# A change to a kernel

A Trainium2 kernel in Tile. Each change is traced through the code before it is run; then its result is given, and at the end why.

## The inputs

From the reference program:

~~~python
D_MODEL = 1024
BATCH = 1
SEQ = 512
DEPTH = 2
GRID_W = 64
CTX_LEN = 256
FOUR_GROUPS = 4
FOUR_GROUP_W = D_MODEL // 16
FOUR_WIDTH = FOUR_GROUPS * FOUR_GROUP_W
RET_HEADS = 4
RET_HEAD_DIM = (3 * D_MODEL // 8) // 4
RET_WIDTH = RET_HEADS * RET_HEAD_DIM
NA_HEADS = 6
NA_HEAD_DIM = (3 * D_MODEL // 8) // 6
NA_WIDTH = NA_HEADS * NA_HEAD_DIM
PROJ_WIDTH = FOUR_WIDTH + 4 * RET_WIDTH + 3 * NA_WIDTH
SPLIT_IDX = (FOUR_WIDTH,
             FOUR_WIDTH + RET_WIDTH,
             FOUR_WIDTH + 2 * RET_WIDTH,
             FOUR_WIDTH + 3 * RET_WIDTH,
             FOUR_WIDTH + 4 * RET_WIDTH,
             FOUR_WIDTH + 4 * RET_WIDTH + NA_WIDTH,
             FOUR_WIDTH + 4 * RET_WIDTH + 2 * NA_WIDTH)
RET_CHUNK = 128
NA_WIN_ROWS = 8
NA_WIN_COLS = 16
NA_QBLOCK_COLS = 16
NA_KBLOCK_COLS = NA_QBLOCK_COLS + NA_WIN_COLS
D_FF = ((8 * D_MODEL // 3 + 255) // 256) * 256
ROPE_BASE = 10000.0
NORM_EPS = 1e-6
NEG_INF = -1e30
_drawn_inputs = setup_inputs
def setup_inputs(seed: int = 0) -> dict:
    key = jax.random.key(seed)
    ks = jax.random.split(key, 20)
    nrm = lambda k, shape, s: jax.random.normal(k, shape, jnp.float32) * s
    gamma0 = 1.0 - 2.0 ** (-5.0 - np.arange(RET_HEADS))
    logit0 = jnp.asarray(np.log(gamma0 / (1.0 - gamma0)).astype(np.float32))
    return {
        "x": nrm(ks[0], (BATCH, SEQ, D_MODEL), 1.0),
        "c": nrm(ks[1], (BATCH, D_MODEL), 1.0),
        "ctx": nrm(ks[2], (BATCH, CTX_LEN, D_MODEL), 1.0),
        "c_ctx": nrm(ks[3], (D_MODEL,), 1.0),
        "w_ada": nrm(ks[4], (DEPTH, D_MODEL, 6 * D_MODEL), 0.5 * D_MODEL ** -0.5),
        "b_ada": nrm(ks[5], (DEPTH, 6 * D_MODEL), 0.01),
        "g_mix": 1.0 + nrm(ks[6], (DEPTH, D_MODEL), 0.05),
        "w_in": nrm(ks[7], (DEPTH, D_MODEL, PROJ_WIDTH), D_MODEL ** -0.5),
        "ret_decay_logit": logit0[None, None, :] + nrm(ks[8], (DEPTH, 2, RET_HEADS), 0.1),
        "ret_norm_g": 1.0 + nrm(ks[9], (DEPTH, RET_WIDTH), 0.05),
        "w_four": nrm(ks[10], (DEPTH, FOUR_WIDTH, FOUR_WIDTH), FOUR_WIDTH ** -0.5),
        "na_rpb": nrm(ks[11], (DEPTH, NA_HEADS, 2 * NA_WIN_ROWS - 1, 2 * NA_WIN_COLS - 1), 0.1),
        "w_out": nrm(ks[12], (DEPTH, D_MODEL, D_MODEL), D_MODEL ** -0.5),
        "g_ffn": 1.0 + nrm(ks[13], (DEPTH, D_MODEL), 0.05),
        "w1": nrm(ks[14], (DEPTH, D_MODEL, D_FF), D_MODEL ** -0.5),
        "w3": nrm(ks[15], (DEPTH, D_MODEL, D_FF), D_MODEL ** -0.5),
        "w2": nrm(ks[16], (DEPTH, D_FF, D_MODEL), D_FF ** -0.5),
        "g_final": 1.0 + nrm(ks[17], (D_MODEL,), 0.05),
    }
def setup_inputs(seed=0):
    import zlib
    import numpy as np
    out = dict(_drawn_inputs(seed))
    spreads = {}
    factors = {'b_ada': 3.607, 'g_mix': 2.967, 'ret_norm_g': 6.584, 'na_rpb': 8.0, 'g_ffn': 6.245}
    for name, (base, spread) in spreads.items():
        noise = np.random.default_rng([zlib.crc32(name.encode()), seed]).standard_normal(out[name].shape)
        drawn = base * np.exp(spread * noise) if base else spread * noise
        out[name] = jnp.asarray(drawn.astype(out[name].dtype))
    for name, factor in factors.items():
        out[name] = (out[name] * factor).astype(out[name].dtype)
    return out
~~~

## The kernel

This version passes the check below. Parts that the changes do not touch are left out, as marked.

~~~python
from contextlib import ExitStack
import concourse.bass as bass
import concourse.tile as tile
from concourse import mybir
from concourse._compat import with_exitstack
F32 = mybir.dt.float32
F32R = mybir.dt.float32r
AF = mybir.ActivationFunctionType
OP = mybir.AluOpType
P = 128
D = 1024
NK = 8
NLAT = 512
NCTX = 256
NTOK = NLAT + NCTX
NFF = 22
DEPTH = 2
EPS = 1e-6
KSCALE = 96 ** -0.5
LAT = (0, NLAT)
CTX = (NLAT, NCTX)
HALF_A = (0, 256)
HALF_B = (256, 256)
FFN_PARTS = ((0, 8), (8, 8), (16, 6))
NCOL = 0.4219
# ... lines 26 to 31 stand in the diff
        self.raw_bufs, self.bufs = raw_bufs, bufs
# ... lines 33 to 38 stand in the diff
    def issue(self):
# ... lines 40 to 51 stand in the diff
            self.n_dma += 1
    def split(self):
        k = self.k
        j = self.n_split
        key, ap, callback = self.units[j]
        self.issue()
        if j not in self.raw:
            self.flush()
        raw = self.raw.pop(j)
        if callback is not None:
            self.pending.append((callback, raw))
        else:
            n = ap.shape[-1]
# ... lines 65 to 71 stand in the diff
        self.n_split += 1
        self.issue()
    def pump(self):
        while self.n_split < len(self.units) and self.live < self.bufs:
            self.split()
    def flush(self):
        now, self.pending = self.pending, []
        for callback, raw in now:
            callback(raw)
        del now
        self.issue()
    def get(self, key):
        self.flush()
        self.pump()
        return self.parts.pop(self.index[key])
    def done(self):
        self.live -= 1
        self.pump()
def merge(*gens):
    live = [[g, total, 0.0] for g, total in gens]
    while live:
        e = min(live, key=lambda e: e[2] / e[1])
        try:
            e[2] += next(e[0])
        except StopIteration:
            live.remove(e)
def chain(*gens):
    for g in gens:
        yield from g
def run(*gens):
    for g in gens:
        for _ in g:
            pass
class Kern:
    def __init__(self, ctx, tc, a, out, dbg=None):
        self.ctx, self.tc, self.a, self.out, self.dbg = ctx, tc, a, out, dbg
        self.nc = tc.nc
        self.pool = ctx.enter_context(tc.tile_pool(name="sb", bufs=1))
        self.psum = ctx.enter_context(tc.tile_pool(name="ps", bufs=8, space=bass.MemoryType.PSUM))
        self.dram = ctx.enter_context(tc.tile_pool(name="dr", bufs=1, space=bass.MemoryType.DRAM))
        self.n = 0
        self.tabs = {}
    def table(self, key, ap):
        t = self.pool.tile([P, ap.shape[-1]], F32, tag="tab", bufs=2, name=self.nm("tab"))
        self.nc.sync.dma_start(t, ap)
        self.tabs[key] = t
    def nm(self, s):
        self.n += 1
        return f"{s}_{self.n}"
    def act(self, dt=F32, cols=NTOK, name="a"):
        return self.pool.tile([P, cols], dt, tag="a", bufs=self.NA, name=self.nm(name))
    def tmp(self, dt=F32, cols=512, name="t"):
        return self.pool.tile([P, cols], dt, tag="t", bufs=self.NT, name=self.nm(name))
    def small(self, cols, name="s"):
        return self.pool.tile([P, cols], F32, tag="s", bufs=6, name=self.nm(name))
    def ps(self, name="p"):
        return self.psum.tile([P, 512], F32, tag="p", bufs=8, name=self.nm(name))
    def const(self, shape, name, dt=F32):
        return self.pool.tile(shape, dt, tag=name, bufs=1, name=name)
# ... lines 131 to 145 left out
        self.cst = self.const([P, C_END], "cst")
# ... lines 147 to 180 left out
    def ada_unit(self, *q):
        self.w.add(("ada",) + q, self.a["w_ada"][q], callback=lambda raw: self.ada(raw, *q))
    def ada(self, raw, layer, part, half, u):
# ... lines 184 to 186 left out
        ps = self.ada_ps
# ... lines 188 to 200 left out
        if layer == 0 and part < 2:
            if half == 0:
                self.ada_t = self.ps("adat")
            pt = self.ada_t
# ... lines 205 to 213 left out
        dram, got = self.ada_dram, self.ada_in
# ... lines 215 to 225 left out
    def ada_sum(self, layer, part, m, groups=True):
# ... lines 227 to 235 left out
        if part in (1, 4):
# ... lines 237 to 242 left out
    def sumsq(self, x, m, acc, st):
        nc = self.nc
        c0, n = st
        if m == 0:
            nc.scalar.activation(acc[:, :n], x[m][:, c0 : c0 + n], AF.Square)
        else:
            sq = self.tmp(name="sq")
            nc.scalar.activation(sq[:, :n], x[m][:, c0 : c0 + n], AF.Square)
            nc.vector.tensor_add(acc[:, :n], acc[:, :n], sq[:, :n])
    def rstd(self, acc, n):
        nc = self.nc
        ps = self.ps("ssq")
        nc.tensor.matmul(ps[:, :n], self.ones, acc[:, :n], start=True, stop=True)
        rs = self.tmp(name="rstd")
        nc.scalar.activation(rs[:, :n], ps[:, :n], AF.Sqrt, bias=self.eps, scale=1.0 / D)
        nc.vector.reciprocal(rs[:, :n], rs[:, :n])
        return rs
    def modulate(self, x, rs, st, layer, f, h):
        nc = self.nc
        c0, n = st
        s = 1 if c0 >= NLAT else 0
        sl = slice(c0, c0 + n)
        ts = {}
        for i in range(NK + 1):
            if i < NK:
                t = ts[i] = self.tmp(name="hn")
                nc.vector.tensor_mul(t[:, :n], x[i][:, sl], rs[:, :n])
                nc.scalar.activation(
# ... lines 271 to 274 left out
                    scale=self.gs[:, layer, f, s, i : i + 1],
                )
            if i > 0:
                t = ts.pop(i - 1)
                hi, lo = h[0][i - 1][:, sl], h[1][i - 1][:, sl]
                if i % 2 == 0:
                    nc.scalar.copy(hi, t[:, :n])
                    nc.vector.tensor_sub(lo, t[:, :n], hi.bitcast(F32))
                else:
                    nc.vector.tensor_copy(hi, t[:, :n])
                    nc.gpsimd.tensor_sub(lo, t[:, :n], hi.bitcast(F32))
                yield 0
    def norm(self, x, acc, st, layer, f, h):
        rs = self.rstd(acc, st[1])
        yield 0
        yield from self.modulate(x, rs, st, layer, f, h)
    def new_h(self):
        return [[self.act(F32R, name=f"h{p}") for _ in range(NK)] for p in range(2)]
    def proj(self, key, h, streams, evac):
        wh, wl = self.w.get(key)
        for st in streams:
            c0, n = st
            ps = self.ps("proj")
            for k in range(NK):
                c = slice(P * k, P * k + P)
                self.mm3(
                    ps[:, :n],
                    (wh[:, c], wl[:, c]),
                    (h[0][k][:, c0 : c0 + n], h[1][k][:, c0 : c0 + n]),
                    k == 0,
                    k == NK - 1,
                )
                yield 3 * n * NCOL
            if st is streams[-1]:
                self.w.done()
            evac(st, ps)
# ... lines 311 to 316 stand in the diff
                if g == 0:
                    held.append(self.w.get(key))
                wh, wl = held[u]
                for j in range(2):
                    k = 2 * u + j
                    c = slice(384 * j, 384 * j + 384)
                    for t in tiles:
                        ts = slice(P * t, P * t + P)
                        self.mm3(
# ... lines 326 to 336 stand in the diff
                i, c = t // 2, 384 * (t % 2)
                self.split_ps(out[0][i][:, c : c + 384], out[1][i][:, c : c + 384], ps[t][:, :384])
    def evac_split(self, dst):
        def f(st, ps):
            c0, n = st
            self.split_ps(dst[0][:, c0 : c0 + n], dst[1][:, c0 : c0 + n], ps[:, :n])
        return f
    def evac_rope(self, dst, tab):
        nc = self.nc
        def f(st, ps):
            c0, n = st
            if c0 >= NLAT:
                self.split_ps(dst[0][:, c0 : c0 + n], dst[1][:, c0 : c0 + n], ps[:, :n])
                return
            q, sw = self.tmp(name="rq"), self.tmp(name="rsw")
# ... lines 352 to 387 stand in the diff
            v.scalar_tensor_tensor(o, p, KSCALE, s, op0=OP.mult, op1=OP.mult)
        o3 = out.rearrange("p (c r) -> p c r", r=8)
        p3 = ps.rearrange("p (c r) -> p c r", r=8)
        if t == 0:
            go(o3, p3, st[:, S_E:S_CC].rearrange("p (r c) -> p c r", c=64))
        elif t < 4:
            s3 = st[:, S_T:S_E].rearrange("p (r c) -> p c r", c=96)
            go(o3[:, 8:64], p3[:, 8:64], s3[:, 48 - 16 * t + 0 : 104 - 16 * t])
            go(o3[:, 0:8], p3[:, 0:8], s3[:, 104 - 16 * t : 112 - 16 * t])
        else:
            r0 = 2 * (5 - t)
            go(o3, p3, st[:, S_CX:S_END].rearrange("p (r c) -> p c r", c=64)[:, :, r0 : r0 + 8])
# ... lines 400 to 405 stand in the diff
        def score(it):
            kind, t = it
            ps = self.ps("rs")
            a, hi, lo = self.tmp(name="ra"), self.tmp(F32R, name="rah"), self.tmp(F32R, name="ral")
            if kind == "lat":
                ks = slice(P * t, P * t + P)
                self.mm3(ps, (k[0][0:96, ks], k[1][0:96, ks]), (q[0][0:96, :512], q[1][0:96, :512]), True, True)
                self.decay_mul(a, ps, st, t)
                cost = 3 * 512 * NCOL
            else:
                for m in range(2):
                    ks = slice(512 + P * m, 640 + P * m)
                    self.mm3(
                        ps[:, 256 * m : 256 * m + 256],
                        (k[0][0:96, ks], k[1][0:96, ks]),
# ... lines 421 to 424 left out
                for m in range(2):
                    s0 = S_CC + P * (1 - m)
                    nc.vector.scalar_tensor_tensor(
                        a[:, 256 * m : 256 * m + 256],
                        ps[:, 256 * m : 256 * m + 256],
                        KSCALE,
                        st[:, s0 : s0 + 256],
                        op0=OP.mult,
                        op1=OP.mult,
# ... lines 434 to 440 stand in the diff
            kind, t = it
            hi, lo = done.pop(it)
            def vt(i):
                c = 384 * (i % 2) + 96 * h
                return tuple(v[p][i // 2][:, c : c + 96] for p in range(2))
            if kind == "lat":
# ... lines 447 to 449 left out
                self.mm3(ps[0:96, :], vt(t), (hi, lo), t == 0, t == 5)
                cost = 3 * 512 * NCOL
                if t == 5:
                    self.put_o(o, h, ps, LAT)
            else:
                ps = self.ps("rav")
                for m in range(2):
                    c = slice(256 * m, 256 * m + 256)
                    self.mm3(ps[0:96, :256], vt(4 + m), (hi[:, c], lo[:, c]), m == 0, m == 1)
                cost = 6 * 256 * NCOL
                self.put_o(o, h, ps, CTX)
            return cost
        lag = 2
        for i in range(len(items) + lag):
# ... lines 464 to 475 stand in the diff
        if h < 3:
            nc.scalar.copy(o[h][0:96, c0 : c0 + n], ps[0:96, :n])
        else:
            for c in range(3):
                nc.scalar.copy(o[c][96:128, c0 : c0 + n], ps[32 * c : 32 * c + 32, :n])
    def readout(self, layer, o, gate, y, streams):
        nc = self.nc
        w = sum(n for _, n in streams)
        sq = [self.act(name="osq") for _ in range(3)]
# ... lines 485 to 491 left out
        yield 2500
        blk = self.cst[:, C_BLK : C_BLK + P]
        for c in range(3):
            for c0, n in streams:
                ps = self.ps("oss")
                sl = slice(c0, c0 + n)
                nc.tensor.matmul(ps[:, :n], blk, sq[c][:, sl], start=True, stop=True)
                nc.scalar.activation(sq[c][:, sl], ps[:, :n], AF.Sqrt, bias=self.eps, scale=1.0 / 96)
                nc.vector.reciprocal(sq[c][:, sl], sq[c][:, sl])
                yield 4 * n * NCOL
            g = self.vec[:, V_RETG + 3 * layer + c : V_RETG + 3 * layer + c + 1]
            nc.vector.scalar_tensor_tensor(y[c][:, :w], o[c][:, :w], g, gate[c][:, :w], op0=OP.mult, op1=OP.mult)
            nc.gpsimd.tensor_mul(y[c][:, :w], y[c][:, :w], sq[c][:, :w])
    def na_evac_q(self, dst, dst3):
        nc = self.nc
        def put(hi, lo, p):
            nc.scalar.activation(hi, p, AF.Copy, scale=0.125)
            nc.vector.scalar_tensor_tensor(lo, p, 0.125, hi.bitcast(F32), op0=OP.mult, op1=OP.subtract)
        def f(st, ps):
            c0, n = st
            put(dst[0][:, c0 : c0 + n], dst[1][:, c0 : c0 + n], ps[:, :n])
            if c0 == 0:
                p = ps.rearrange("p (a b) -> p a b", b=64)[:, 0:8:7, :]
                put(*(d.rearrange("p (a b) -> p a b", b=64) for d in dst3), p)
        return f
    def na_head(self, layer, h, q, q3, k, v, y, with_ctx):
# ... lines 518 to 520 left out
        tab = self.tabs.pop(("rpb", h))
        if h < 5:
            self.table(("rpb", h + 1), self.a["rpb"][layer, h + 1])
        zero = tab[:, 128:384]
        items = list(range(5 if with_ctx else 4))
        pt = [self.pool.tile([P, 2048], F32R, tag="pt", bufs=2, name=self.nm("pt")) for _ in range(2)]
# ... lines 527 to 530 left out
        def kr(c0, n):
            return tuple(x[r, c0 : c0 + n] for x in k)
        def soft(ps, bias, c0, n, e, d):
            s = self.small(4, "sm")
            src, dst = ps[:, c0 : c0 + n], e[:, c0 : c0 + n]
            if len(bias.shape) == 3:
                b = bias.shape[2]
                src, out = (x.rearrange("p (a b) -> p a b", b=b) for x in (src, dst))
# ... lines 539 to 632 left out
        if with_ctx:
            yield values(4)
    def four_tables(self, raw):
        nc = self.nc
        out = []
        for c in range(2):
            ps = self.ps("m")
            w = raw[:, 256 * c : 256 * c + 256]
            nc.tensor.matmul(ps[:, 0:256], raw[:, 512:640], w, start=True, stop=True)
            nc.tensor.matmul(ps[:, 256:512], raw[:, 640:768], w, start=True, stop=True)
            t = (self.act(F32R, 512, "mh"), self.act(F32R, 512, "ml"))
            self.split_ps(t[0], t[1], ps)
            out.append(t)
        return out
    def fourier(self, layer, wf, u, y, with_ctx):
        nc = self.nc
        m = self.four_tables(wf)
        yield 1700
        nt = 6 if with_ctx else 4
        pr = []
        for t in range(nt):
# ... lines 654 to 659 left out
            pr.append(p)
            yield 6 * 512 * NCOL
        psl = [self.ps("fy") for _ in range(2)]
        for t in range(4):
            th, tl = self.w.get(("dft", layer, t))
            for j in range(2):
                for s in range(2):
# ... lines 667 to 674 left out
                    yield 3 * 512 * NCOL
            self.w.done()
        for j in range(2):
            nc.scalar.copy(y[j][:, 0:512], psl[j])
        if with_ctx:
            th, tl = self.w.get(("dft", layer, 4))
            for j in range(2):
# ... lines 682 to 687 left out
                            (pr[4 + t][0][:, c], pr[4 + t][1][:, c]),
                            (th[:, ms], tl[:, ms]),
                            t == 0 and s == 0,
                            t == 1 and s == 1,
                        )
# ... lines 693 to 705 stand in the diff
                    (w[0][:, c], w[1][:, c]),
                    (src[0][k][:, c0 : c0 + n], src[1][k][:, c0 : c0 + n]),
# ... lines 708 to 721 stand in the diff
                    one(w, m, st)
                self.w.done()
            else:
# ... lines 725 to 730 stand in the diff
            self.w.done()
            for _ in range(1 if i == 0 else 3):
                next(norm, None)
        if norm:
            run(norm)
def build(tc, a, out, ctx, dbg=None, opts=None):
# ... lines 737 to 739 left out
    nc = tc.nc
    ctx.enter_context(tc.manual_schedule())
    k.constants()
    w = k.w = WeightStream(k, opts["RAW"], opts["WB"])
    for q in [(0, part, half, u) for part in (0, 1) for half in (0, 1) for u in range(4)]:
# ... lines 745 to 751 stand in the diff
            add("rv", u)
        for c in range(3):
            add("rq", c)
            add("rk", c)
        for c in range(3):
            add("rg", c)
        for u in range(4):
            add("nv", u)
        for c in range(3):
            add("nq", c)
            add("nk", c)
        for c in range(2):
            add("f", c)
        for t in range(5 - lat_only):
            add("dft", t, ap=a["dft"][t])
        for m in range(NK):
            add("out", m)
        n_mix = len(main)
        for f0, nf in FFN_PARTS:
            for f in range(f0, f0 + nf):
                add("w1", f, ap=a["w1"][layer, f])
                add("w3", f, ap=a["w3"][layer, f])
# ... lines 774 to 791 stand in the diff
    x = [k.act(name="x") for _ in range(NK)]
    def load_x(st):
        sl = slice(st[0], st[0] + st[1])
        for m in range(NK):
            nc.sync.dma_start(x[m][:, sl], a["x"][:, m, sl])
    acc = {}
    def first_norm(st):
        acc[st] = k.tmp(name="acc")
        for m in range(NK):
# ... lines 801 to 822 stand in the diff
        full = (LAT, CTX)
# ... lines 824 to 831 stand in the diff
        k3 = [k.act(F32R, name="k3") for _ in range(2)]
        o = [k.act(name="o") for _ in range(3)]
        qk = {}
        def ret_proj(c):
            tab = k.tabs.pop(("rope", c))
            if c < 2:
                k.table(("rope", c + 1), a["rope"][c + 1])
            q = [k.act(F32R, name="rq") for _ in range(2)]
            kk = [k.act(F32R, name="rk") for _ in range(2)]
            yield from k.proj(("rq", layer, c), h, qs, k.evac_rope(q, tab))
            yield from k.proj(("rk", layer, c), h, full, k.evac_rope(kk, tab))
            for p in range(2):
                for dst, src, n in ((q3, q, wt), (k3, kk, NTOK)):
                    nc.sync.dma_start(
                        dst[p][32 * c : 32 * c + 32, :n].bitcast(F32), src[p][96:128, :n].bitcast(F32)
                    )
            qk[c] = (q, kk)
        def ret_att(hd):
            q, kk = qk.pop(hd) if hd < 3 else (q3, k3)
            yield from k.ret_head(layer, hd, q, kk, rv, o, delta, wc)
# ... lines 852 to 858 stand in the diff
        def ret_gate(c):
            def ev(st, ps):
                c0, n = st
                nc.scalar.activation(gate[c][:, c0 : c0 + n], ps[:, :n], AF.Silu)
            yield from k.proj(("rg", layer, c), h, qs, ev)
        merge((chain(ret_att(2), ret_att(3)), 2 * ta), (chain(*[ret_gate(c) for c in range(2)]), 2 * tp / 2))
        run(ret_gate(2))
        del q3, k3, delta
# ... lines 867 to 871 left out
        nv = [[k.act(F32R, name="nv") for _ in range(3)] for _ in range(2)]
        nqk = {}
        def na_proj(c):
            q = [k.act(F32R, name="nq") for _ in range(2)]
            kk = [k.act(F32R, name="nk") for _ in range(2)]
            b3 = [k.pool.tile([P, P], F32R, tag="nq3", bufs=4, name=k.nm("nq3")) for _ in range(2)]
            yield from k.proj(("nq", layer, c), h, qs, k.na_evac_q(q, b3))
            yield from k.proj(("nk", layer, c), h, full, k.evac_split(kk))
            nqk[c] = (q, b3, kk)
        k.table(("rpb", 0), a["rpb"][layer, 0])
        def na_pair(c):
            q, b3, kk = nqk.pop(c)
            y[5 + c] = k.act(name="yn")
            for hd in (2 * c, 2 * c + 1):
                yield from k.na_head(layer, hd, q, b3, kk, nv, y[5 + c], wc)
# ... lines 887 to 891 left out
        tn = 23000 if wc else 17500
        merge((na_proj(1), tp), (na_pair(0), tn))
        merge((na_proj(2), tp), (na_pair(1), tn))
        ysp = [[None] * 8, [None] * 8]
        def y_split(cs):
            for c in cs:
# ... lines 898 to 901 left out
                yield 0
        def four():
            u = [[k.act(F32R, name="u") for _ in range(2)] for _ in range(2)]
# ... lines 905 to 907 left out
            for c in range(2):
                yield from k.proj(("f", layer, c), h, qs, k.evac_split(u[c]))
# ... lines 910 to 912 left out
            yield from k.fourier(layer, wf, u, y, wc)
            yield from y_split(range(0, 7))
        merge((four(), 39000 if wc else 27000), (na_pair(2), tn))
        for c in range(8):
            k.debug(f"y{layer}{c}", y[c][:, :wt])
        run(y_split([7]))
        del y
        x = []
        for m in range(NK):
            t = k.act(name="x")
            nc.sync.dma_start(t[:, :wt], (a["x"][:, m, :] if layer == 0 else xd[m])[:, :wt])
            x.append(t)
        s1, s2 = (HALF_A, HALF_B) if last else (LAT, CTX)
        acc = {}
        def after(m, st):
            k.sumsq(x, m, acc[st], st)
        h = k.new_h()
# ... lines 930 to 936 stand in the diff
        def ffn_mm(ps, ww, kk, st):
            c, sl = slice(P * kk, P * kk + P), slice(st[0], st[0] + st[1])
            k.mm3(
                ps[:, : st[1]], (ww[0][:, c], ww[1][:, c]), (h[0][kk][:, sl], h[1][kk][:, sl]), kk == 0, kk == NK - 1
            )
# ... lines 942 to 948 left out
        def ffn_chunk(f, streams, g):
            ws = w.get(("w1", layer, f)), w.get(("w3", layer, f))
            for st in streams:
                ps = [k.ps("f"), k.ps("f")]
                for i in range(2):
                    for kk in range(NK):
                        ffn_mm(ps[i], ws[i], kk, st)
                    if st is streams[-1]:
                        w.done()
                ffn_evac(*ps, g, st)
        def ffn_first(gs):
            ws = [w.get((n, layer, f)) for f in range(2) for n in ("w1", "w3")]
            for i, st in enumerate((s1, s2)):
                ps = [k.ps("f") for _ in range(4)]
                if i == 0:
# ... lines 964 to 980 stand in the diff
                for p in range(2):
                    i = f - f0
                    if i == 0:
                        big[p] = k.pool.tile([P, 3 * NTOK], F32R, tag="pt", bufs=2, name=k.nm("g"))
                    g[p].append(big[p][:, NTOK * i : NTOK * (i + 1)] if i < 3 else k.act(F32R, name="g"))
# ... lines 986 to 991 stand in the diff
                k.residual(keys, nf, g, x, layer, 5, (LAT,) if last else (s1, s2))
                continue
            h = None if last else k.new_h()
            acc.update({st: k.tmp(name="acc") for st in (s1, s2)})
            def final(st):
                rs = k.rstd(acc[st], st[1])
                yield 0
                sl = slice(st[0], st[0] + st[1])
                for m in range(NK):
                    nc.vector.scalar_tensor_tensor(
                        x[m][:, sl], x[m][:, sl], k.vec[:, V_GFIN + m : V_GFIN + m + 1], rs[:, : st[1]],
                        op0=OP.mult, op1=OP.mult,
                    )
                    nc.sync.dma_start(out[:, m, sl], x[m][:, sl])
                    yield 0
            n1, n2 = (final(st) if last else k.norm(x, acc[st], st, layer + 1, 0, h) for st in (s1, s2))
            k.residual(keys, nf, g, x, layer, 5, (s1, s2), after, n1)
# ... lines 1009 to 1017 stand in the diff
    import numpy as np
    f = np.float32
    t = np.arange(NLAT)
    r, c = t % 8, (t // 8 + 56) % 64
    nat = r * 64 + c
    cst = np.zeros((P, C_END), f)
    p = np.arange(P)
    cst[:, C_ID : C_ID + P] = np.eye(P)
    cst[:, C_BLK : C_BLK + P] = (p[:, None] // 96) == (p[None, :] // 96)
# ... lines 1027 to 1030 left out
    al = 2 * np.pi * ((nat[:, None] * nat[None, :]) % NLAT) / NLAT
    sc = 1 / np.sqrt(NLAT * 64.0)
# ... lines 1033 to 1053 left out
    delta = np.zeros((P, S_END), f)
    rr = np.arange(8)
    cc = np.arange(96)
    delta[:, S_T:S_E] = (
        64 * rr[None, :, None] + (cc - 40)[None, None, :] - 64 * rp[:, None, None] - cp[:, None, None]
    ).reshape(P, -1)
    c64 = (np.arange(64) + 56) % 64
    delta[:, S_E:S_CC] = (
        64 * rr[None, :, None] + c64[None, None, :] - 64 * rp[:, None, None] - ((cp + 56) % 64)[:, None, None]
    ).reshape(P, -1)
    delta[:, S_CC:S_CX] = np.arange(384)[None, :] - 128 - p[:, None]
    r10 = np.arange(10)
    delta[:, S_CX:S_END] = (64 * r10[None, :, None] + c64[None, None, :] + 128 - p[:, None, None]).reshape(P, -1)
    return nat, cst, dft64, dft, rope, delta
# ... lines 1068 to 1105 left out
def _layout(x, c, ctx, c_ctx, w_ada, b_ada, g_mix, w_in, ret_decay_logit, ret_norm_g, w_four,
            na_rpb, w_out, g_ffn, w1, w3, w2, g_final):
    import numpy as np
    nat, cst, dft64, dft, rope, delta = _tables()
# ... lines 1110 to 1133 left out
    f, rq, rk, rv, rg, nq, nk, nv = np.split(w_in, [256 + 384 * i for i in range(7)], axis=-1)
# ... lines 1135 to 1144 left out
    tab = na_rpb[:, :, dr, dc]
# ... lines 1146 to 1170 left out
~~~

## The check

Each version is built for the chip and then run in the instruction-level simulator with its race detector on. The run must end, and the outputs must be finite and agree with the reference within bounds. A version can fail by a data race, a semaphore race, a deadlock, NaN or inf, wrong values, a read of memory that it has not written, or a refusal by the build. The simulator fills memory that was never written with NaN and refuses most reads of bytes that still belong to an earlier tile. Tile gives a tile its slot at its first write; tiles of one tag take their slots in the order in which the code first writes them, while other ready work may be reordered; a deadlock over slots is found when the kernel is built.

## Change 1, to the kernel above

~~~diff
--- before.py
+++ after.py
@@ -26,6 +26,7 @@
 V_C, V_BADA, V_GMIX, V_GFFN, V_GFIN, V_RETG, V_DEC, V_SEL, V_END = 0, 16, 112, 128, 144, 152, 158, 174, 176
 C_ID, C_BLK, C_END = 0, 128, 256
 S_T, S_E, S_CC, S_CX, S_END = 0, 768, 1280, 1664, 2304
+STRIPS = (("t", S_T, S_E), ("e", S_E, S_CC), ("cc", S_CC, S_CX), ("cx", S_CX, S_END))
 class WeightStream:
     def __init__(self, kern, raw_bufs, bufs):
         self.k = kern
@@ -33,6 +34,7 @@
         self.units, self.index = [], {}
         self.raw, self.parts, self.pending = {}, {}, []
         self.n_dma = self.n_split = self.live = 0
+        self.fast = False
     def add(self, key, ap, callback=None):
         self.index[key] = len(self.units)
         self.units.append((key, ap, callback))
@@ -40,12 +42,13 @@
         k = self.k
         while self.n_dma < len(self.units):
             j = self.n_dma
-            if len(self.raw) + sum(r is not None for _, r in self.pending) >= (self.raw_bufs if j >= 16 else 3 * self.raw_bufs):
+            if len(self.raw) + sum(r is not None for _, r in self.pending) >= (self.raw_bufs if j >= 16 else self.raw_bufs + 2 * self.bufs):
                 break
             ap = self.units[j][1]
             tag = ("wraw", self.raw_bufs)
             if j < 16:
-                tag = (("whi", self.bufs), ("wlo", self.bufs), tag)[j % 3]
+                room = 2 * self.bufs + self.raw_bufs
+                tag = ("whi", self.bufs) if j % room < self.bufs else ("wlo", self.bufs) if j % room < 2 * self.bufs else tag
             t = k.pool.tile([P, ap.shape[-1]], F32, tag=tag[0], bufs=tag[1], name=f"wr{j}")
             k.nc.sync.dma_start(t, ap)
             self.raw[j] = t
@@ -65,7 +68,10 @@
             hi = k.pool.tile([P, n], F32R, tag="whi", bufs=self.bufs, name=f"wh{j}")
             lo = k.pool.tile([P, n], F32R, tag="wlo", bufs=self.bufs, name=f"wl{j}")
             k.nc.scalar.copy(hi, raw)
-            k.nc.gpsimd.tensor_sub(lo, raw, hi.bitcast(F32))
+            c = 5 * n // 8 if self.fast else 0
+            if c:
+                k.nc.vector.tensor_sub(lo[:, :c], raw[:, :c], hi[:, :c].bitcast(F32))
+            k.nc.gpsimd.tensor_sub(lo[:, c:], raw[:, c:], hi[:, c:].bitcast(F32))
             self.parts[j] = (hi, lo)
             self.live += 1
         del raw
@@ -311,6 +317,7 @@
     def proj_v(self, keys, h, out, ctx_norm=None):
         groups = [range(6)] if ctx_norm is None else [range(4), range(4, 6)]
         held = []
+        ctx_norm, start, step = ctx_norm or (None, 0, 0)
         for g, tiles in enumerate(groups):
             ps = {t: self.ps("v") for t in tiles}
             for u, key in enumerate(keys):
@@ -326,11 +333,13 @@
                             ps[t][:, :384], (h[0][k][:, ts], h[1][k][:, ts]), (wh[:, c], wl[:, c]), k == 0, k == NK - 1
                         )
                         yield 3 * 384 * NCOL
-                    if ctx_norm and g == 0 and k >= 1:
-                        next(ctx_norm, None)
-                        next(ctx_norm, None)
+                    if ctx_norm and g == 0 and k >= start:
+                        for _ in range(1 if k == start else step):
+                            next(ctx_norm, None)
                 if g == len(groups) - 1:
                     self.w.done()
+                    if u == 3:
+                        self.w.fast = False
             if ctx_norm and g == 0:
                 run(ctx_norm)
             for t in tiles:
@@ -352,36 +361,56 @@
             nc.scalar.copy(q, ps)
             nc.vector.stream_shuffle(sw, q, [i ^ 16 for i in range(32)])
             nc.vector.tensor_mul(q, ps, tab[:, 0:512])
-            nc.vector.tensor_mul(sw, sw, tab[:, 512:1024])
+            nc.gpsimd.tensor_mul(sw, sw, tab[:, 512:1024])
             nc.vector.tensor_add(q, q, sw)
             nc.scalar.copy(dst[0][:, :512], q)
             nc.vector.tensor_sub(dst[1][:, :512], q, dst[0][:, :512].bitcast(F32))
         return f
-    def strips(self, layer, h, delta, with_cc):
+    def strip_piece(self, layer, h, piece, delta, st):
         nc = self.nc
         i = 8 * layer + h
         lf, lb, nlb = self.lg[:, i : i + 1], self.lg[:, i + 4 : i + 5], self.nlg[:, i + 4 : i + 5]
+        ident = self.cst[:, C_ID : C_ID + P]
+        if piece == "cx":
+            t = self.act(cols=640, name="dback")
+            nc.vector.tensor_scalar(out=t, in0=delta, scalar1=-1.0, scalar2=768.0, op0=OP.mult, op1=OP.add)
+            nc.scalar.activation(t, t, AF.Exp, scale=lb)
+            nc.scalar.activation(st, delta, AF.Exp, scale=lf)
+            nc.gpsimd.tensor_add(st, st, t)
+            return
+        nc.vector.tensor_scalar(out=st, in0=delta, scalar1=nlb, scalar2=None, op0=OP.mult)
+        nc.vector.scalar_tensor_tensor(st, delta, lf, st, op0=OP.mult, op1=OP.min)
+        nc.scalar.activation(st, st, AF.Exp)
+        if piece == "t":
+            v = st.rearrange("p (r c) -> p r c", c=96)[:, :, 40:56]
+            nc.gpsimd.tensor_add(v, v, ident.rearrange("p (c r) -> p r c", r=8))
+        elif piece == "e":
+            v = st.rearrange("p (r c) -> p r c", c=64)[:, :, 0:16]
+            nc.gpsimd.tensor_add(v, v, ident.rearrange("p (c r) -> p r c", r=8))
+        else:
+            nc.gpsimd.tensor_add(st[:, P : 2 * P], st[:, P : 2 * P], ident)
+    def strips(self, layer, h, delta, with_cc):
         st = self.pool.tile([P, S_END], F32, tag="pt", bufs=2, name=self.nm("strip"))
-        e = S_CX if with_cc else S_CC
-        t = st[:, 0:640]
-        nc.vector.tensor_scalar(
-            out=t, in0=delta[:, S_CX:S_END], scalar1=-1.0, scalar2=768.0, op0=OP.mult, op1=OP.add
-        )
-        nc.scalar.activation(t, t, AF.Exp, scale=lb)
-        nc.scalar.activation(st[:, S_CX:S_END], delta[:, S_CX:S_END], AF.Exp, scale=lf)
-        nc.vector.tensor_add(st[:, S_CX:S_END], st[:, S_CX:S_END], t)
-        nc.vector.tensor_scalar(out=st[:, :e], in0=delta[:, :e], scalar1=nlb, scalar2=None, op0=OP.mult)
-        nc.vector.scalar_tensor_tensor(st[:, :e], delta[:, :e], lf, st[:, :e], op0=OP.mult, op1=OP.min)
-        nc.scalar.activation(st[:, :e], st[:, :e], AF.Exp)
-        ident = self.cst[:, C_ID : C_ID + P]
-        v = st[:, S_T:S_E].rearrange("p (r c) -> p r c", c=96)[:, :, 40:56]
-        nc.vector.tensor_add(v, v, ident.rearrange("p (c r) -> p r c", r=8))
-        v = st[:, S_E:S_CC].rearrange("p (r c) -> p r c", c=64)[:, :, 0:16]
-        nc.vector.tensor_add(v, v, ident.rearrange("p (c r) -> p r c", r=8))
-        if with_cc:
-            v = st[:, S_CC + P : S_CC + 2 * P]
-            nc.vector.tensor_add(v, v, ident)
+        if layer > 0:
+            for lo, hi in ((0, S_CC), (S_CX, S_END)):
+                self.nc.sync.dma_start(st[:, lo:hi], self.strip_dram[h, :, lo:hi])
+            return st
+        for piece, lo, hi in STRIPS:
+            self.strip_piece(layer, h, piece, delta[:, lo:hi], st[:, lo:hi])
         return st
+    def strips_ahead(self, layer):
+        self.strip_dram = self.dram.tile([4, P, S_END], F32, tag="strips", bufs=1, name="strips")
+        for piece, lo, hi in STRIPS:
+            if piece == "cc":
+                continue
+            delta = self.act(cols=hi - lo, name="delta")
+            self.nc.sync.dma_start(delta, self.a["delta"][:, lo:hi])
+            yield
+            for h in range(4):
+                st = self.act(cols=hi - lo, name="strip")
+                self.strip_piece(layer, h, piece, delta, st)
+                yield
+                self.nc.sync.dma_start(self.strip_dram[h, :, lo:hi], st)
     def decay_mul(self, out, ps, st, t):
         v = self.nc.vector
         def go(o, p, s):
@@ -400,6 +429,8 @@
     def ret_head(self, layer, h, q, k, v, o, delta, with_ctx):
         nc = self.nc
         st = self.next_strip
+        if layer > 0 and h < 3:
+            self.next_strip = self.strips(layer, h + 1, delta, with_ctx)
         items = [("lat", t) for t in range(6)] + ([("ctx", 0)] if with_ctx else [])
         done = {}
         av = {}
@@ -434,7 +465,7 @@
                     )
                 cost = 6 * 256 * NCOL
             nc.scalar.copy(hi, a)
-            nc.vector.tensor_sub(lo, a, hi.bitcast(F32))
+            (nc.gpsimd if t % 2 else nc.vector).tensor_sub(lo, a, hi.bitcast(F32))
             done[it] = (hi, lo)
             return cost
         def values(it):
@@ -464,12 +495,12 @@
             cost = 0
             if i < len(items):
                 cost += score(items[i])
-            if i == len(items) - 1 and h < 3:
+            if i == len(items) - 1 and h < 3 and layer == 0:
                 self.next_strip = self.strips(layer, h + 1, delta, with_ctx)
             yield cost
             if i >= lag:
                 yield values(items[i - lag])
-        yield 6000 if h < 3 else 0
+        yield 6000 if h < 3 and layer == 0 else 0
     def put_o(self, o, h, ps, st):
         nc = self.nc
         c0, n = st
@@ -693,13 +724,11 @@
                 yield 12 * 256 * NCOL
                 nc.scalar.copy(y[j][:, 512:768], ps[:, :256])
             self.w.done()
-    def residual(self, keys, nk, src, x, layer, part, streams, after=None, norm=None):
-        nc = self.nc
-        def one(w, m, st):
+    def residual(self, keys, nk, src, x, layer, part, streams, after=None, norm=None, late=0):
+        nc = self.nc
+        def mms(ps, w, st, ks):
             c0, n = st
-            s = 1 if c0 >= NLAT else 0
-            ps = self.ps("res")
-            for k in range(nk):
+            for k in ks:
                 c = slice(P * k, P * k + P)
                 self.mm3(
                     ps[:, :n],
@@ -708,14 +737,33 @@
                     k == 0,
                     k == nk - 1,
                 )
+        def put(ps, m, st):
+            c0, n = st
+            s = 1 if c0 >= NLAT else 0
             xs = x[m][:, c0 : c0 + n]
             nc.vector.scalar_tensor_tensor(
                 xs, ps[:, :n], self.mod[:, layer, part, s, m : m + 1], xs, op0=OP.mult, op1=OP.add
             )
             if after:
                 after(m, st)
+        def one(w, m, st):
+            ps = self.ps("res")
+            mms(ps, w, st, range(nk))
+            put(ps, m, st)
         held = {}
-        for m in range(NK):
+        if late:
+            first = []
+            for m in range(late):
+                w = self.w.get(keys[m])
+                for st in streams:
+                    first.append((self.ps("res"), w, m, st))
+                    mms(first[-1][0], w, st, range(nk - 1))
+            for ps, w, m, st in first:
+                mms(ps, w, st, [nk - 1])
+                if st is streams[-1]:
+                    self.w.done()
+                put(ps, m, st)
+        for m in range(late, NK):
             w = self.w.get(keys[m])
             if norm is None or m < 4:
                 for st in streams:
@@ -725,6 +773,7 @@
                 one(w, m, streams[0])
                 held[m] = w
         if norm:
+            self.w.fast = True
             nc.scalar.activation(self.warm, self.eps, AF.Sqrt)
         for i, (m, w) in enumerate(held.items()):
             one(w, m, streams[1])
@@ -745,7 +794,7 @@
         k.ada_unit(*q)
     def weights_of(layer):
         lat_only = layer == DEPTH - 1
-        main = []
+        main, between = [], {}
         def add(n, *idx, ap=None):
             main.append(((n, layer) + idx, a["w_" + n][(layer,) + idx] if ap is None else ap))
         for u in range(4):
@@ -774,18 +823,17 @@
             for m in range(NK):
                 add("w2", f0, m, ap=a["w2"][layer, m, :, P * f0 : P * (f0 + nf)])
         for lo, hi, ada in (
-            (0, n_mix, [(layer, p) for p in range(2, 6)] if layer == 0 else []),
-            (n_mix, len(main), [(layer + 1, p) for p in range(6)] if layer + 1 < DEPTH else []),
+            (6 if layer == 0 else 0, n_mix - 6, [(layer, p) for p in range(2, 6)] if layer == 0 else []),
+            (n_mix + 6, len(main) - 12, [(layer + 1, p) for p in range(6)] if layer + 1 < DEPTH else []),
         ):
             units = [(l, p, hf, u) for l, p in ada for hf in range(2) for u in range(4)]
-            first = 6 if layer == 0 and lo == 0 else 0
-            n, done = hi - lo - 12 - first, 0
-            for i, (key, ap) in enumerate(main[lo:hi]):
-                w.add(key, ap)
-                want = max(0, min(len(units), -(-len(units) * (i + 1 - first) // n)))
-                for q in units[done:want]:
-                    k.ada_unit(*q)
-                done = max(done, want)
+            for i in range(lo, hi):
+                n = len(units) * (i - lo) // (hi - lo), len(units) * (i + 1 - lo) // (hi - lo)
+                between.setdefault(i, []).extend(units[n[0] : n[1]])
+        for i, (key, ap) in enumerate(main):
+            w.add(key, ap)
+            for q in between.get(i, []):
+                k.ada_unit(*q)
     for layer in range(DEPTH):
         weights_of(layer)
     xd = k.dram.tile([NK, P, NTOK], F32, tag="xd", bufs=1, name="xd")
@@ -801,22 +849,25 @@
             k.sumsq(x, m, acc[st], st)
     w.issue()
     load_x(LAT)
+    nc.sync.dma_start(k.cst, a["cst"])
     k.decay_logs()
-    first_norm(LAT)
     for i in range(16):
         w.split()
         w.flush()
         w.flush()
-        if i == 11:
+        if i == 8:
+            first_norm(LAT)
+        elif i == 11:
             rs = k.rstd(acc[LAT], LAT[1])
+        elif i == 12:
+            load_x(CTX)
+    w.fast = True
     w.split()
-    load_x(CTX)
-    nc.sync.dma_start(k.cst, a["cst"])
     w.split()
     h = k.new_h()
     run(k.modulate(x, rs, LAT, 0, 0, h))
     first_norm(CTX)
-    ctx_norm = k.norm(x, acc[CTX], CTX, 0, 0, h)
+    ctx_norm = k.norm(x, acc[CTX], CTX, 0, 0, h), 1, 2
     del x, rs
     for layer in range(DEPTH):
         last = layer == DEPTH - 1
@@ -824,8 +875,10 @@
         qs = (LAT,) if last else full
         wc = not last
         wt = NLAT if last else NTOK
-        delta = k.pool.tile([P, S_END], F32, tag="pt", bufs=2, name=k.nm("delta"))
-        nc.sync.dma_start(delta, a["delta"])
+        delta = None
+        if layer == 0:
+            delta = k.pool.tile([P, S_END], F32, tag="pt", bufs=2, name=k.nm("delta"))
+            nc.sync.dma_start(delta, a["delta"])
         rv = [[k.act(F32R, name="rv") for _ in range(3)] for _ in range(2)]
         run(k.proj_v([("rv", layer, u) for u in range(4)], h, rv, ctx_norm))
         q3 = [k.act(F32R, name="q3") for _ in range(2)]
@@ -852,7 +905,7 @@
         k.table(("rope", 0), a["rope"][0])
         k.next_strip = k.strips(layer, 0, delta, wc)
         run(ret_proj(0))
-        tp, ta = (15600 if wc else 13000), (16300 if wc else 13800)
+        tp, ta = (15600 if wc else 13000), (16300 if wc else 7800)
         merge((ret_proj(1), tp), (ret_att(0), ta))
         merge((ret_proj(2), tp), (ret_att(1), ta))
         gate = [k.act(name="gate") for _ in range(3)]
@@ -930,7 +983,7 @@
         acc.update({st: k.tmp(name="acc") for st in (s1, s2)})
         k.residual(
             [("out", layer, m) for m in range(NK)], NK, ysp, x, layer, 2, (s1, s2), after,
-            k.norm(x, acc[s1], s1, layer, 1, h),
+            k.norm(x, acc[s1], s1, layer, 1, h), late=2,
         )
         del ysp
         ctx_norm = k.norm(x, acc[s2], s2, layer, 1, h)
@@ -964,17 +1017,19 @@
                     for kk in range(NK):
                         for j in range(4):
                             ffn_mm(ps[j], ws[j], kk, st)
-                        if kk >= 1:
-                            next(ctx_norm, None)
-                            next(ctx_norm, None)
+                        if kk >= 3:
+                            for _ in range(1 if kk == 3 else 2):
+                                next(ctx_norm, None)
                     run(ctx_norm)
                 else:
                     for j in range(4):
                         for kk in range(NK):
                             ffn_mm(ps[j], ws[j], kk, st)
                         w.done()
+                    w.fast = False
                 for j in range(2):
                     ffn_evac(ps[2 * j], ps[2 * j + 1], gs[j], st)
+        ahead = None if last else k.strips_ahead(layer + 1)
         for f0, nf in FFN_PARTS:
             g, big = [[], []], [None, None]
             for f in range(f0, f0 + nf):
@@ -986,6 +1041,8 @@
                 if f == 1:
                     ffn_first([[g[0][j], g[1][j]] for j in range(2)])
                 elif f > 1:
+                    if not last and f > 3:
+                        next(ahead, None)
                     ffn_chunk(f, (LAT,) if last else (s1, s2), [g[0][-1], g[1][-1]])
             keys = [("w2", layer, f0, m) for m in range(NK)]
             if f0 + nf < NFF:
@@ -1009,9 +1066,10 @@
             if last:
                 run(n2)
             else:
-                ctx_norm = n2
+                ctx_norm = n2, 4, 3
         del g, big
         if not last:
+            run(ahead)
             for m in range(NK):
                 nc.sync.dma_start(xd[m][:, :NLAT], x[m][:, :NLAT])
 def _tables():
~~~

### Trace

**1. Hunks in order.**
- `STRIPS` names four column ranges of the decay strip; `self.fast` is a new flag.
- `issue`: the first 16 raw tiles take tags `whi`, `wlo`, `wraw` in blocks; the cap becomes `raw_bufs + 2 * bufs`.
- `split`: the `lo` subtraction is cut at `5 * n // 8` between Vector and GpSimd.
- `proj_v`: `ctx_norm` is a tuple (generator, start, step); `fast` is cleared at u == 3.
- `evac_rope`: one multiply moves to GpSimd.
- `strip_piece`, `strips`, `strips_ahead`: strips are built by piece; layer 1's go through DRAM tile `strips`; a 640-column `dback` uses tag `a`.
- `ret_head`: layer 1 loads the next strip at the start; odd-t `lo` goes to GpSimd.
- `residual`: `late=2` opens four PSUM groups first.
- `weights_of`: new ada spacing through `between`.
- Start-up: `cst` load, `first_norm(LAT)` and `load_x(CTX)` move.
- FFN: `ahead` is stepped from f > 3; layer 1 has no `delta` tile.

**2. `issue` slots.** RAW and WB stand in lines left out. With B = `bufs`, R = `raw_bufs`, room = 2B + R, units 0..B-1 take `whi`, B..2B-1 `wlo`, 2B..room-1 `wraw`, and unit j + room returns to unit j's tag. Units retire in order and the cap equals room, so no tag exceeds its slots. Can unit 16 find `wraw` full? It needs fewer than R raws outstanding in all, so at most R-1 slots are held. Unit 16's `hi` comes after all 16 callbacks, since each trip ends in `w.flush()`. Closed for any B and R.

**3. `split`.** For n = 1024, c = 640; for n = 768, c = 480. `lo[:, :c]` and `lo[:, c:]` meet exactly and cover `lo`. Both inputs are SBUF tiles, legal for either engine, and both come after `scalar.copy(hi, raw)`. The two writes are disjoint and cover `lo`, so nothing is left unwritten.

**4. `proj_v`.** `groups` is computed from the tuple before the unpacking, so the split into range(4) and range(4, 6) holds. `norm` has 1 + 8 yields. Layer 0 (start 1, step 2): 1 + 6×2 = 13 steps. Layer 1 (4, 3): 1 + 3×3 = 10. Group 0 reads only columns 0..511 of `h`; `run(ctx_norm)` finishes before group 1 reads 512..767. In `ffn_first`, `ctx_norm` is again a bare generator, and the later tuple is bound only for the next layer. PSUM there: four `v` or `f` banks plus one `ssq`.

**5. Strip contents.** On layer 0 the pieces 0:768, 768:1280, 1280:1664 and 1664:2304 cover `S_END`. The slice `st[:, P : 2 * P]` inside `cc` is columns 1408..1535, the old `S_CC + P` range. `cx` computes 768 - delta, then the two exponentials, then their sum, as before, with `t` in its own tile. `ident` comes from `cst`, whose DMA now precedes `decay_logs`. The GpSimd operands are all SBUF, in two or three dimensions with a plain partition dimension; that engine is barred from PSUM.

**6. Is layer 1's strip fully written before it is read?** `strips_ahead` writes 0:768, 768:1280 and 1664:2304 for h 0..3. `strips` reads 0:1280 and 1664:2304: exactly these. SBUF columns 1280..1663 stay unwritten; they are read only by the `ctx` item, present only `if with_ctx`, and `wc` is False on layer 1. The generator has 3×(1+4) = 15 yields; f = 4..21 gives 18 steps, so it ends in the FFN, and `run(ahead)` closes any rest. The Trainium skill states that DMAs are not ordered by sharing a queue, so the write and the read need a semaphore; the DRAM region is a pool tile, whose RAW dependency Tile tracks, as with `xd`.

**7. Slots of tag `pt` (2).** Layer 0: `delta` plus one strip; the next strip follows the last `score`, so the old strip's readers are earlier. Layer 1: strip 0 and strip 1, no `delta`. At h = 1 strip 2 takes strip 0's slot; does head 0 still read it? `ret_att(0)` has run out in its `merge`. At h = 3 no load is made. The FFN's `big` tiles were last read in the residual before. No tile waits on a later reader.

**8. Tag `a`.** NA is unseen, but the passing `residual` holds `ysp` (16), `x` (8) and `h` (16) at once: norm is fully stepped (1+3+3+3 = 10) while `ysp` is still read, so NA is at least 40. FFN now: x 8, h 16, g 2×5 = 10, delta and up to two strips: 37. Retention on layer 0, counting all of these as if live together: h 16, rv 6, q3/k3 4, o 3, two q/k sets 8, `dback` 1: at most 38. Both fit.

**9. `residual` with late=2.** Four banks, (m, stream) for m = 0, 1, receive k = 0..6, then each takes k = 7 with the stop flag. Each group has its own bank, so one group's start cannot clear another's `has_written` bits; the skill ties clearing to one bank and its quadrants. Weights held: 2, while the passing code already holds 4. `after` still visits m = 0 first for each stream, so `acc` is initialised before additions. The remaining loop starts at m = 2 and m = 4..7 are held as before.

**10. Ada spacing.** Layer 0's n_mix = 4+6+3+4+6+2+5+8 = 38; 32 units are spread over i = 6..31. Does part 2 arrive before `out`? It is the first eight units, done by i = 12, and `out` begins at i = 30. Part 4 (units 16..23) ends by i = 25; part 5 ends after i = 31, needed only in the FFN residual. Layer 1: 48 units over i = 44..93 of 106, all before the last `w2` block at 98. Each unit is added once, as the floor fractions telescope. The callbacks' bodies are mostly left out.

**11. Start-up and the rest.** `first_norm(LAT)` at i = 8 precedes `rstd` at 11; `load_x(CTX)` at 12 precedes `first_norm(CTX)`, and its columns are disjoint from LAT's. In `evac_rope`, `sw` and `tab` are SBUF; the `ps` multiply remains on Vector. `score`'s `a` and `hi` are SBUF. The changed `ta` only alters the interleave.

**12. Weighing.** No fault follows. The riskiest new access is layer 1's strip load from DRAM with its unwritten middle; the matching ranges, `run(ahead)`, and the absent `ctx` item close it. The remaining doubt is the unseen NT, RAW and WB values. The forecast is that the version passes.

Verdict before the run: it passes the check (chance of passing: 87 in 100).

### Result

The version passed the check.

## Why change 1 passed

A near version produced NaN or inf:

~~~text
NonfiniteError: strips_4993 has 49152 nan elements, 16.666666666666664%
~~~

From that version to this one (the hunks that bear on the fault; 16 others are left out):

~~~diff
--- before.py
+++ after.py
@@ -385,5 +393,6 @@
         st = self.pool.tile([P, S_END], F32, tag="pt", bufs=2, name=self.nm("strip"))
         if layer > 0:
-            self.nc.sync.dma_start(st, self.strip_dram[h])
+            for lo, hi in ((0, S_CC), (S_CX, S_END)):
+                self.nc.sync.dma_start(st[:, lo:hi], self.strip_dram[h, :, lo:hi])
             return st
         for piece, lo, hi in STRIPS:
~~~

The place where it could most easily have broken is layer 1's strip load. `strips_ahead` skips one piece with `if piece == "cc": continue`, so the DRAM tile `strips` is written only in columns 0:768, 768:1280 and 1664:2304. Columns 1280:1664 stay unwritten, and the simulator fills them with NaN.

The passing version reads back only what was written: `for lo, hi in ((0, S_CC), (S_CX, S_END))` gives 0:1280 and 1664:2304. The gap left in the SBUF tile is read only by the `("ctx", 0)` item, which exists only `if with_ctx`, and layer 1 passes `wc = not last`, which is False.

The near version loaded the whole row, `dma_start(st, self.strip_dram[h])`. Its message fits exactly: 128 × 384 = 49152 elements, and 384 / 2304 = 16.67%, on a tile named `strips`. The rule, from the message and the check's NaN fill, is that a DMA must not take in bytes nobody wrote, even if no later instruction uses them.

`run(ahead)`, also new in change 1, is not the cure: the generator ends on its 16th step and f = 4..21 gives 18.

On a chip. No chip run of this version is shown, and a pass in the simulator leaves that open.

The trace in hindsight. Step 6 decided it: it matched written ranges with read ranges and named the absent `ctx` item as the reason the SBUF gap is unread.

Step 8 is false in "norm is fully stepped (1+3+3+3 = 10) while `ysp` is still read". Before the last `one(w, 7)` reads `ysp`, 1+3+3 = 7 steps have run, so six of the eight `h` pairs are written: 16 + 8 + 12 = 36 tiles. The bound of 40 then holds only if slots stay taken until `del ysp`, which the trace did not show. Its FFN count also leaves out `dback`, which `strip_piece` puts on tag `a` there too for the `cx` piece. The 38 and 37 were thus not shown to fit; the pass settles that the tiles do.

Steps 2, 8 and 10 touch left-out option values or callback bodies; the pass settles those doubts for the simulator.

To carry over. When a change precomputes pieces into a DRAM scratch tile and skips one, compare the column ranges written with those each later DMA loads, then check that every reader of the loaded tile avoids the gap.
